# A change to a kernel

A Trainium2 kernel in Tile. Each change is traced through the code before it is run; then its result is given, and at the end why.

## The inputs

From the reference program:

~~~python
D_MODEL = 1024
BATCH = 1
SEQ = 512
DEPTH = 1
CTX_LEN = 256
GRID_W = 64
CHUNK = 64
EPS = 1e-6
GLA_HEADS = 4
GLA_DK = 64
GLA_DV = 128
GLA_INNER = GLA_HEADS * GLA_DV
GLA_RANK = 16
GLA_GATE_NORM = 16.0
SSD_HEADS = 8
SSD_P = 64
SSD_N = 64
SSD_GROUPS = 2
SSD_INNER = SSD_HEADS * SSD_P
SSD_CONV_DIM = SSD_INNER + 2 * SSD_GROUPS * SSD_N
CONV_K = 3
D_MIX = GLA_INNER + SSD_INNER
D_FF = -(-8 * D_MODEL // (3 * 256)) * 256
PROJ_SIZES = (GLA_HEADS * GLA_DK, GLA_HEADS * GLA_DK, GLA_INNER, GLA_INNER, 2 * GLA_RANK,
              SSD_INNER, SSD_CONV_DIM, 2 * SSD_HEADS)
D_IN_PROJ = sum(PROJ_SIZES)
PROJ_SPLITS = tuple(int(s) for s in np.cumsum(PROJ_SIZES)[:-1])
DEPTH_2 = 2
N_BRANCH = 4
BRANCH_WIDTH = 256
HEAD_DIM = 64
N_HEADS = BRANCH_WIDTH // HEAD_DIM
MLA_Q_RANK = 256
MLA_KV_RANK = 128
MLA_NOPE_DIM = 64
MLA_ROPE_DIM = 32
MLA_V_DIM = BRANCH_WIDTH // N_HEADS
ROPE_BASE = 10000.0
CONV_CH = BRANCH_WIDTH
CONV_WIDTH = 31
FORGET_BIAS_INIT = 3.0
TOP_K = 2
def setup_inputs(seed=0):
    out = dict(first_inputs(seed))
    for name, value in second_inputs(seed + 1).items():
        if name != "x":
            out[name + "_2"] = value
    return out
def setup_inputs(seed=0):
    import zlib
    import numpy as np
    out = dict(_drawn_inputs(seed))
    spreads = {}
    factors = {'conv_b': 4.02,
     'gla_bg_f': 2.769,
     'gla_bg_b': 2.969,
     'b_gate_2': 8.0,
     'b_forget_2': 56.232,
     'mla_q_norm_2': 8.0,
     'mla_kv_norm_2': 8.0,
     'conv_b_2': 6.546,
     'conv_ln_g_2': 7.291,
     'conv_ln_b_2': 8.0,
     'b_router_group_2': 4.623,
     'b_router_expert_2': 6.121}
    for name, (base, spread) in spreads.items():
        noise = np.random.default_rng([zlib.crc32(name.encode()), seed]).standard_normal(out[name].shape)
        drawn = base * np.exp(spread * noise) if base else spread * noise
        out[name] = jnp.asarray(drawn.astype(out[name].dtype))
    for name, factor in factors.items():
        out[name] = (out[name] * factor).astype(out[name].dtype)
    return out
~~~

## The kernel

This version passes the check below. Parts that the changes do not touch are left out, as marked.

~~~python
from contextlib import ExitStack
import numpy as np
import concourse.bass as bass
import concourse.tile as tile
from concourse import mybir
F32 = mybir.dt.float32
F32R = mybir.dt.float32r
BF = mybir.dt.bfloat16
I32 = mybir.dt.int32
AF = mybir.ActivationFunctionType
OP = mybir.AluOpType
AX = mybir.AxisListType.X
PSUM = bass.MemoryType.PSUM
DRAM = bass.MemoryType.DRAM
D = 1024
T = 512
TC = 256
TA = T + TC
# ... lines 19 to 24 left out
class Cols:
    def __init__(self):
        self.at = {}
        self.parts = []
        self.n = 0
    def add(self, name, a):
        a = np.ascontiguousarray(a)
        self.at[name] = self.n
        self.parts.append(a)
# ... lines 34 to 41 left out
def pack(i):
    i = {k: np.asarray(v) for k, v in i.items()}
    a = {}
    a["x"] = i["x"].reshape(T, D)
    a["ctx"] = i["ctx"].reshape(TC, D)
# ... lines 47 to 51 left out
    lrdt = np.concatenate([lr, dt], axis=2)
    units = [xbc[:, :, 0:256], xbc[:, :, 256:512], xbc[:, :, 512:768], lrdt, k, v[:, :, :256], v[:, :, 256:], q,
# ... lines 54 to 68 left out
    V = C1
    V.add("bmod", per_part(i["b_mod"][0]))
    V.add("nmix", per_part(i["norm_mix_pre"][0]))
    V.add("nffn", per_part(i["norm_ffn_pre"][0]))
# ... lines 73 to 79 left out
    V = C2
    for l in range(2):
# ... lines 82 to 110 left out
        V.add(f"cg{l}", per_part(g("conv_ln_g")))
# ... lines 112 to 117 left out
    for n, c in enumerate((C0, C1, C2)):
        a[f"cst{n}"] = np.ascontiguousarray(np.concatenate(c.parts, axis=1))
    R = Cols()
# ... lines 121 to 123 left out
    R.add("nmixp", i["norm_mix_post"][0])
    R.add("nffnp", i["norm_ffn_post"][0])
# ... lines 126 to 130 left out
    a["rows"] = np.concatenate(R.parts)
    return a, (C0, C1, C2), R
def consts():
# ... lines 134 to 137 left out
    C0.add("ident", (r == c).astype(f))
# ... lines 139 to 160 left out
class K:
    def __init__(self, tc, aps, out, C, R, dbg=None):
        self.tc, self.nc, self.i, self.out = tc, tc.nc, aps, out
        self.R, self.C, self.dbg = R, C, dbg
        self.ct = {}
        self.es = ExitStack()
        self.cst = self.es.enter_context(tc.tile_pool(name="cst", bufs=1))
        self.wraw = self.es.enter_context(tc.tile_pool(name="wraw", bufs=3))
        self.wsp = self.es.enter_context(tc.tile_pool(name="wsp", bufs=6))
        self.small = self.es.enter_context(tc.tile_pool(name="small", bufs=3))
        self.consts(0, self.cst)
    def dump(self, name, ap):
        if self.dbg is not None and name in self.dbg:
            self.nc.gpsimd.dma_start(self.dbg[name], ap)
# ... lines 175 to 177 left out
    def load(self, name, off, n):
        R = self.wraw.tile([128, 2048], F32, name="R")
        self.nc.sync.dma_start(R[:, :n], self.flat_ap(name, off, 128, n))
        return R
    def row(self, name, off, n, p=128):
        t = self.i["rows"]
# ... lines 184 to 194 left out
    def split(self, ap, n, lo=None):
        nc = self.nc
        H = self.wsp.tile([128, 512], F32R, name="H")
        L = self.wsp.tile([128, 512], F32R, name="L")
        nc.scalar.copy(H[:, :n], ap)
        (lo or nc.vector).tensor_sub(L[:, :n], ap, H[:, :n])
        return H, L
    def mm3(self, out, aH, aL, bH, bL, first, last):
        mm = self.nc.tensor.matmul
        mm(out, aH, bH, start=first, stop=False)
        mm(out, aH, bL, start=False, stop=False)
        mm(out, aL, bH, start=False, stop=last)
    def halves(self, R, kt, w, lo=None):
# ... lines 208 to 210 left out
        for k0 in range(0, kt, hk):
            k1 = min(kt, k0 + hk)
            H, L = self.split(R[:, k0 * w:k1 * w], (k1 - k0) * w, lo and lo[k0 // hk])
            Hv, Lv = (t[:, :(k1 - k0) * w].rearrange("p (k w) -> p k w", w=w) for t in (H, L))
            res += [(Hv[:, k - k0], Lv[:, k - k0]) for k in range(k0, k1)]
        return res
    def o1(self, R, kt, w, cts, toks, alloc, evac, lo=None):
        self.o1_s(self.halves(R, kt, w, lo), kt, cts, toks, alloc, evac)
    def o1_s(self, ks, kt, cts, toks, alloc, evac):
        for ci, (c0, m) in enumerate(cts):
            ps = alloc(ci)
            for k in range(kt):
                H, L = ks[k]
                for (xH, xL), t0, n, o in toks[ci] if isinstance(toks, dict) else toks:
                    self.mm3(ps[:m, o:o + n], H[:, c0:c0 + m], L[:, c0:c0 + m],
                             xH[:, k, t0:t0 + n], xL[:, k, t0:t0 + n], k == 0, k == kt - 1)
            evac(ci, ps)
    def o2a(self, R, kt, w, tts, alloc, evac, lo=None):
        self.o2a_s(self.halves(R, kt, w, lo), kt, tts, alloc, evac, 0, w)
    def o2a_s(self, ks, kt, tts, alloc, evac, c0, n):
        for (xH, xL), t, to in tts:
            ps = alloc(to)
            s = slice(t * 128, t * 128 + 128)
            for k in range(kt):
                H, L = ks[k]
                self.mm3(ps[:, :n], xH[:, k, s], xL[:, k, s], H[:, c0:c0 + n], L[:, c0:c0 + n], k == 0, k == kt - 1)
            evac(to, ps)
    def o2b(self, name, off, kts, xH, xL, kbase, alloc, evac):
        ps = [alloc(tt) for tt in range(4)]
        nk = sum(kts)
        k = 0
        for n in kts:
            R = self.load(name, off, n * 512)
            off += 128 * n * 512
            for H, L in self.halves(R, n, 512):
                for tt in range(4):
                    s = slice(tt * 128, tt * 128 + 128)
                    self.mm3(ps[tt], xH[:, kbase + k, s], xL[:, kbase + k, s], H, L, k == 0, k == nk - 1)
                k += 1
        for tt in range(4):
            evac(tt, ps[tt])
        return off
    def rsqrt(self, y, v, n):
        nc = self.nc
        t = self.small.tile([128, 64], F32, name="rs_t")[:, :n]
        nc.vector.tensor_scalar(y.bitcast(I32), v.bitcast(I32), -0.5, 1597463007.0, op0=OP.mult, op1=OP.add)
        for _ in range(3):
            nc.vector.tensor_mul(t, y, y)
# ... lines 259 to 266 stand in the diff
        p = self.bank()
        Rv = R.rearrange("p (k w) -> p k w", w=256)
# ... lines 269 to 284 stand in the diff
                                 start=True, stop=True)
        u0, n = us[0], len(us)
        b = k.vec("bmod", 2 * u0, 2 * n)[:, :, None].to_broadcast([128, 2 * n, 2])
        nc.vector.tensor_tensor(k.mT[:, 2 * u0:2 * u0 + 2 * n], p[:, :4 * n].rearrange("p (a b) -> p a b", b=2), b, op=OP.add)
    def scale(self, c0, gain, name):
        k = self.k
        s = k.c1p.tile([128, 8, 2], F32, name=name)
# ... lines 292 to 301 stand in the diff
            p = self.bank()
            nc.tensor.matmul(p[:, :256], k.con("selb"), row, start=True, stop=True)
            s = slice(256 * n, 256 * n + 256)
            nc.vector.tensor_tensor(M[:, s], p[:, :256], nb[:, 0], op=OP.add)
            nc.gpsimd.tensor_mul(M[:, s], M[:, s], nb[:, 1])
def block1_start(k):
    tc, nc = k.tc, k.nc
    V, A, G = nc.vector, nc.scalar, nc.gpsimd
# ... lines 310 to 315 left out
    with ExitStack() as es:
        P = lambda name, bufs, **kw: es.enter_context(tc.tile_pool(name=name, bufs=bufs, reuse_waits="tile", **kw))
        pp = P("pp", 2, space=PSUM)
        ps = P("ps", 2, space=PSUM)
        mp, m1 = P("mod", 2), P("mod1", 1)
# ... lines 321 to 326 left out
        xin = [m1.tile([128, D], F32, name=f"xin{t}") for t in range(6)]
        junk = m1.tile([128, D], F32, name="junk")
        ss = m1.tile([128, 6], F32, name="ss")
        rst = m1.tile([128, 6], F32, name="rst")
        def tokens(n):
# ... lines 332 to 335 left out
                A.activation(junk, xin[t], AF.Square, accum_out=ss[:, t:t + 1])
            if ts:
                c = slice(ts[0], ts[1] + 1)
                V.tensor_scalar(ss[:, c], ss[:, c], 1.0 / D, 1e-6, op0=OP.mult, op1=OP.add)
# ... lines 340 to 346 stand in the diff
        for kt in range(8):
            p = pp.tile([128, TA], F32, name="bk2", bufs=3)
            for t in range(6):
                nc.tensor.transpose(p[:, t * 128:t * 128 + 128], xin[t][:, kt * 128:kt * 128 + 128], k.con("ident"))
            h = mp.tile([128, TA], F32, name="h", bufs=3)
            for c, s in enumerate((slice(0, T), slice(T, TA))):
                sc, sh = a1[:, kt, c:c + 1], k.mT[:, kt, c:c + 1]
                if kt % 2:
                    A.activation(h[:, s], p[:, s], AF.Identity, scale=sc, bias=sh)
                else:
                    V.tensor_scalar(h[:, s], p[:, s], sc, sh, op0=OP.mult, op1=OP.add)
            for H, L, s in ((hH, hL, slice(0, T)), (cH, cL, slice(T, TA))):
                A.copy(H[:, kt], h[:, s])
                (G if kt in (1, 4, 6) else V).tensor_sub(L[:, kt], h[:, s], H[:, kt])
    return (hH, hL), (cH, cL)
def block1_mixer(k, hl, hc):
    tc, nc = k.tc, k.nc
    V, A, G = nc.vector, nc.scalar, nc.gpsimd
    mm = nc.tensor.matmul
    i = k.i
# ... lines 367 to 372 stand in the diff
        off = 0
        def nxt(n):
            nonlocal off
            R = k.load("win", off, 8 * n)
            off += 128 * 8 * n
            return R
        xs_tok = one.tile([128, 6, 512], F32, name="xs_tok")
# ... lines 380 to 390 stand in the diff
        dtt, av, cumd, ncm, ecum, etot, wst = (sm(n) for n in ("dtt", "av", "cumd", "ncm", "ecum", "etot", "wst"))
        rw = one.tile([128, 40], F32, name="rw")
        G.dma_start(rw[:, 0:16], k.row("alog", 0, 16))
        G.dma_start(rw[:, 16:32], k.row("dtb", 0, 16))
        G.dma_start(rw[:, 32:40], k.row("dskip", 0, 8))
        V.tensor_scalar(mup, k.con("mnf"), 0.0, None, op0=OP.is_lt)
# ... lines 397 to 403 stand in the diff
            ep = P2("ep", 1)
            wg = ep.tile([32, 512], F32, name="wg")
            G.dma_start(wg, i["wg"])
            rmask = ep.tile([128, TA], F32, name="rmask")
            G.memset(rmask, 1.0)
            G.memset(rmask[:, 0:TA:128], 0.0)
            def conv_ev(ft, p):
# ... lines 411 to 415 left out
                A.copy(xp[:, 1:9, 1:65], p[:, :T].rearrange("p (a b) -> p a b", b=64))
                if ctxp:
                    G.memset(xc[:, 0:258:257], 0.0)
                    A.copy(xc[:, 1:257], p[:, T:])
                acc = t3()
                al = acc[:, :T].rearrange("p (a b) -> p a b", b=64)
                E = V
                w = lambda t: k.vec("convw", 6 * t + ft)
                for t in range(9):
                    src = xp[:, t // 3:t // 3 + 8, t % 3:t % 3 + 64]
                    if t == 0:
                        E.tensor_scalar(al, src, w(t), k.vec("convb", ft), op0=OP.mult, op1=OP.add)
                    else:
                        E.scalar_tensor_tensor(al, src, w(t), al, op0=OP.mult, op1=OP.add)
                if ctxp:
                    for t in range(3):
                        src = xc[:, t:t + 256]
                        if t == 0:
                            E.tensor_scalar(acc[:, T:], src, w(3 + t), k.vec("convb", ft), op0=OP.mult, op1=OP.add)
                        else:
                            E.scalar_tensor_tensor(acc[:, T:], src, w(3 + t), acc[:, T:], op0=OP.mult, op1=OP.add)
# ... lines 437 to 468 stand in the diff
                    w = wg[:, 256 * d + 128 * ft:256 * d + 128 * ft + 128]
                    mm(p[:, :T], w, lrdt[0:32, :T], start=True, stop=True)
                    mm(p[:, T:], w, lrdt[0:32, T:], start=True, stop=True)
                    bg = k.vec("bgb" if d else "bgf", ft)
                    a, m = t3(), t3()
                    A.activation(a, p, AF.Abs, bias=bg)
                    A.activation(a, a, AF.Exp, scale=-1.0)
# ... lines 476 to 478 left out
                    c = cum[:, ft, d]
# ... lines 480 to 483 left out
                    cv = c.rearrange("p (c t) -> p c t", t=128)
                    vi = viol[:, 16 * ft + 8 * d:16 * ft + 8 * d + 8].rearrange("p (a b) -> p a b", b=2)
                    V.tensor_tensor(vi, cv[:, 0:4, 0:128:127], cv[:, 0:4, 64:65].to_broadcast([128, 4, 2]), op=OP.subtract)
# ... lines 487 to 492 stand in the diff
            pv = p[:, :288].rearrange("p (c n) -> p c n", n=48)
            bc = lambda ap: ap[:, None, :].to_broadcast([128, 6, 16])
            tm = t3()
# ... lines 496 to 498 left out
            A.activation(de, de, AF.Exp, scale=-1.0)
# ... lines 500 to 509 left out
            na = one.tile([128, 16], F32, name="na")
            A.activation(na, rw[:, 0:16], AF.Exp)
            V.scalar_tensor_tensor(av, dtt, -1.0, bc(na), op0=OP.mult, op1=OP.mult)
            q = bank()
            mm(q[:, 0:48], k.con("trif"), av[:, :, 0:8], start=True, stop=True)
            mm(q[:, 48:96], k.con("trib"), av[:, :, 8:16], start=True, stop=True)
            mm(q[:, 96:192], k.con("ones"), av.rearrange("p c n -> p (c n)"), start=True, stop=True)
# ... lines 517 to 527 left out
            k.dump("dtt", dtt)
            k.dump("cumd", cumd)
            rt = k.xtp.tile([128, 4, 512], F32, name="rt", tag="cH")
            zt = k.xtp.tile([128, 4, 512], F32, name="zt", tag="cL")
            for u in range(4):
                o = rt if u < 2 else zt
                s = slice(256 * (u % 2), 256 * (u % 2) + 256)
                k.o2a(nxt(256), 8, 256, tts[:4], bank,
# ... lines 536 to 541 stand in the diff
        qe = ar1[:, 2048:4096].rearrange("p (f d c t) -> p f d c t", f=2, d=2, c=4)
        two = P("two", 1)
        sgp = one.tile([128, 2, 8, 256], F32, name="sgp")
        ssp = ar2[:, 0:3072].rearrange("p (n e) -> p n e", n=6)
        G.memset(sgp, 0.0)
        G.memset(ar2[:, 0:3072], 0.0)
        et = one.tile([128, 2, 2, 6], F32, name="et")
        def gla_up(S, new, ft, c, ket, e):
            p = rb()
            mm(p[:, :256], ket, vt[:, c, 256 * ft:256 * ft + 256], start=True, stop=True)
# ... lines 552 to 557 left out
        for ft in range(2):
            q = qT[:, ft].rearrange("p (c t) -> p c t", t=128)
            kk = kT[:, ft].rearrange("p (c t) -> p c t", t=128)
            qf, kf = [None] * 2, [None] * 2
            for d in range(2):
                cv = cum[:, ft, d].rearrange("p (c t) -> p c t", t=128)
                e0 = 127 if d == 0 else 0
                arg = t3p.tile([128, 4, 128], F32, name="t3")
                V.tensor_tensor(arg, cv[:, 0:4], cv[:, 0:4, 64:65].to_broadcast([128, 4, 128]), op=OP.subtract)
                V.tensor_scalar(arg, arg, 480.0, -480.0, op0=OP.min, op1=OP.max)
                qf[d] = two.tile([128, 4, 128], F32, name=f"qf{d}", bufs=1)
                kf[d] = two.tile([128, 4, 128], F32, name=f"kf{d}", bufs=1)
                A.activation(qf[d], arg, AF.Exp, scale=1.0 / 16)
                A.activation(kf[d], arg, AF.Exp, scale=-1.0 / 16)
                V.tensor_mul(qf[d], qf[d], q)
                V.tensor_mul(kf[d], kf[d], kk[:, 0:4])
                A.activation(qe[:, ft, d], cv[:, 0:4], AF.Exp, scale=1.0 / 16)
                G.tensor_mul(qe[:, ft, d], qe[:, ft, d], q)
                A.activation(et[:, ft, d], cv[:, :, e0], AF.Exp, scale=1.0 / 16)
                ke = t3p.tile([128, 6, 128], F32, name="t3")
                V.tensor_tensor(ke, cv, cv[:, :, e0:e0 + 1].to_broadcast([128, 6, 128]), op=OP.subtract)
                A.activation(ke, ke, AF.Exp, scale=-1.0 / 16)
                G.tensor_mul(ke, ke, kk)
                kt = two.tile([128, 5, 128], F32, name="ket")
                l0 = d
                p1, p2 = rb(), rb()
                for n in range(3):
                    nc.tensor.transpose(p1[:, n * 128:n * 128 + 128], ke[:, l0 + n], ident)
                for n in range(2):
                    nc.tensor.transpose(p2[:, n * 128:n * 128 + 128], ke[:, 4 + n], ident)
                A.copy(kt[:, 0:3], p1[:, :384].rearrange("p (c t) -> p c t", t=128))
                A.copy(kt[:, 3:5], p2[:, :256].rearrange("p (c t) -> p c t", t=128))
# ... lines 590 to 599 left out
            for hh in range(2):
                s = slice(64 * hh, 64 * hh + 64)
                pd = [rb(), rb()]
                for d in range(2):
                    for c in range(4):
                        mm(pd[d][:, c * 128:c * 128 + 128], kf[d][s, c], qf[d][s, c], start=True, stop=True)
                pv = [x.rearrange("p (c t) -> p c t", t=128) for x in pd]
                o = att[:, ft, hh]
# ... lines 608 to 613 stand in the diff
        V.reduce_sum(fl, pv[0:1, :32], axis=AX)
        fi = one.tile([1, 1], I32, name="fi")
        V.tensor_copy(fi, fl)
        rv = nc.values_load(fi[0:1, 0:1], min_val=0, max_val=8192)
        with tc.If(rv > 0):
            with tc.For_i(0, 128, 1) as it:
                ci = one.tile([128, 2, 2, 4], F32, name="ci")
                qi = one.tile([128, 2, 4], F32, name="qi")
                mi = one.tile([128, 2], F32, name="mi")
                dy1 = bass.ds(it, 1)
                for ft in range(2):
                    V.tensor_copy(ci[:, ft], cum[:, ft, :, :T].rearrange("p d (c t) -> p d c t", t=128)[:, :, :, dy1]
                                  .rearrange("p d c o -> p d (c o)"))
                    V.tensor_copy(qi[:, ft], qT[:, ft].rearrange("p (c t) -> p c t", t=128)[:, :, dy1]
# ... lines 628 to 630 left out
                for ft in range(2):
                    for c in range(4):
                        pg = rb()
                        qs = two.tile([128, 2], F32, name="qs")
                        V.tensor_scalar(qs, k.con("hm", 2), qi[:, ft, c:c + 1], None, op0=OP.mult)
                        for d in range(2):
                            e = t3p.tile([128, 128], F32, name="t3")
                            V.tensor_scalar(e, cum[:, ft, d, c * 128:c * 128 + 128], ci[:, ft, d, c:c + 1], 0.0,
                                            op0=OP.subtract, op1=OP.max)
                            A.activation(e, e, AF.Exp, scale=-1.0 / 16)
                            V.tensor_mul(e, e, kT[:, ft, c * 128:c * 128 + 128])
                            mm(pg[:, 2 * d:2 * d + 2], e, qs, start=True, stop=True)
                        t1 = two.tile([128, 2], F32, name="gt1")
                        V.tensor_scalar(t1, pg[:, 0:2], mi[:, 0:1], None, op0=OP.mult)
# ... lines 645 to 650 stand in the diff
                            wst[:, c, 8 * d:8 * d + 8][:, :, None].to_broadcast([128, 8, 64]), op=OP.mult)
            p = rb()
            mm(p, b_tok[:, c], xw.rearrange("p h e -> p (h e)"), start=True, stop=True)
            if S is not None:
                G.tensor_tensor(new.rearrange("p (h e) -> p h e", e=64), S.rearrange("p (h e) -> p h e", e=64),
                                etot[:, c, 8 * d:8 * d + 8][:, :, None].to_broadcast([128, 8, 64]), op=OP.mult)
# ... lines 657 to 668 left out
        k.dump("Ss", ssp[:, 1])
        ys = one.tile([128, 4, 6], F32, name="ys")
        junk = one.tile([128, 256], F32, name="jk")
        for c in range(4):
            cur, nx = (c + 1) % 2, c % 2
            cs = slice(c * 128, c * 128 + 128)
            py = ps.tile([128, 512], F32, name="py")
            for ft in range(2):
                o = py[:, 256 * ft:256 * ft + 256]
                mm(o, qe[:, ft, 0, c], sgp[:, ft, c], start=True, stop=False)
                mm(o, qe[:, ft, 1, c], sgp[:, ft, 4 + c], start=False, stop=False)
                for hh in range(2):
                    h = 2 * ft + hh
                    mm(o[:, 128 * hh:128 * hh + 128], att[:, ft, hh, c], vt[:, c, 128 * h:128 * h + 128],
# ... lines 683 to 692 stand in the diff
                for d in range(2):
                    pr = rb()
                    for h in range(4):
                        n = 8 * d + 4 * g + h
                        mm(pr[:, 128 * h:128 * h + 128], av[:, c, n:n + 1].to_broadcast([128, 128]),
                           k.con("trib" if d else "trif"), start=True, stop=True)
                    e = two.tile([128, 4, 128], F32, name=f"qf{d}", bufs=1)
                    for h in range(4):
                        n = 8 * d + 4 * g + h
                        V.scalar_tensor_tensor(e[:, h], pr[:, 128 * h:128 * h + 128], ncm[:, c, n:n + 1],
                                               k.con("mnb" if d else "mnf"), op0=OP.subtract, op1=OP.add)
# ... lines 704 to 710 stand in the diff
            y = t3p.tile([128, 8, 64], F32, name="t3")
            t = t3p.tile([128, 8, 64], F32, name="t3")
            for d in range(2):
                pi = rb()
                mm(pi, cTt[:, cs], (ssp[:, cur] if d == 0 else ssp[:, 2 + c]), start=True, stop=True)
                eb = ecum[:, c, 8 * d:8 * d + 8][:, :, None].to_broadcast([128, 8, 64])
# ... lines 717 to 719 left out
            G.tensor_tensor(t, xs_tok[:, c].rearrange("p (h e) -> p h e", e=64),
                            rw[:, 32:40][:, :, None].to_broadcast([128, 8, 64]), op=OP.mult)
# ... lines 722 to 726 left out
            rs = two.tile([128, 6], F32, name="rsm")
# ... lines 728 to 731 left out
                o = rt[:, c, 128 * h:128 * h + 128]
                V.scalar_tensor_tensor(o, py[:, 128 * h:128 * h + 128], rs[:, h:h + 1], o, op0=OP.mult, op1=OP.mult)
            for g in range(2):
                V.tensor_scalar(zt[:, c, 256 * g:256 * g + 256], y2[:, 256 * g:256 * g + 256], rs[:, 4 + g:5 + g], None,
# ... lines 736 to 741 stand in the diff
        for kt in range(8):
            p = rb()
            src = rt if kt < 4 else zt
            c0 = 128 * (kt % 4)
            for t in range(4):
                nc.tensor.transpose(p[:, 128 * t:128 * t + 128], src[:, t, c0:c0 + 128], ident)
            g = k.vec("gnorm") if kt < 4 else k.vec("snorm", kt - 4)
            A.activation(oH[:, kt], p, AF.Copy, scale=g)
            V.scalar_tensor_tensor(oL[:, kt], p, g, oH[:, kt], op0=OP.mult, op1=OP.subtract)
    return oH, oL
def block1_tail(k, oH, oL):
# ... lines 753 to 770 stand in the diff
            def f(t, p):
                o = y[:, t, 512 * half:512 * half + 512]
                if first:
                    A.copy(o, p)
# ... lines 775 to 779 left out
        def residual(M):
            ss = two.tile([128, 4], F32, name="ss")
            rs = two.tile([128, 4], F32, name="rs")
            V.tensor_tensor(ss, sq[:, :, 0], sq[:, :, 1], op=OP.add)
            V.tensor_scalar(ss, ss, 1.0 / D, 1e-6, op0=OP.mult, op1=OP.add)
            k.rsqrt(rs, ss, 4)
            for t in range(4):
                V.scalar_tensor_tensor(y[:, t], y[:, t], rs[:, t:t + 1], M, op0=OP.mult, op1=OP.mult)
                V.tensor_add(xr[:, t], xr[:, t], y[:, t])
# ... lines 789 to 798 stand in the diff
        sx = one.tile([128, 4, 2], F32, name="sx")
        for t in range(4):
            for h in range(2):
                A.activation(junk, xr[:, t, 512 * h:512 * h + 512], AF.Square, accum_out=sx[:, t, h:h + 1])
        V.tensor_tensor(ss, sx[:, :, 0], sx[:, :, 1], op=OP.add)
        V.tensor_scalar(ss, ss, 1.0 / D, 1e-6, op0=OP.mult, op1=OP.add)
# ... lines 805 to 807 left out
        xa = k.xtp.tile([128, 2, D], F32, name="xa", tag="cH")
        xb = k.xtp.tile([128, 2, D], F32, name="xb", tag="cL")
        xn = [xa[:, 0], xa[:, 1], xb[:, 0], xb[:, 1]]
        for t in range(4):
            G.tensor_scalar(xn[t], xr[:, t], rs[:, t:t + 1], None, op0=OP.mult)
        for kt in range(8):
            p = bank()
            for t in range(4):
                nc.tensor.transpose(p[:, 128 * t:128 * t + 128], xn[t][:, 128 * kt:128 * kt + 128], ident)
            h = two.tile([128, T], F32, name="h")
            V.tensor_scalar(h, p, k.a4[:, kt, 0:1], k.mT[:, 24 + kt, 0:1], op0=OP.mult, op1=OP.add)
            A.copy(fH[:, kt], h)
            V.tensor_sub(fL[:, kt], h, fH[:, kt])
        off = 0
        for s in range(2):
            uH = one.tile([128, 11, T], F32R, name="uH")
            uL = one.tile([128, 11, T], F32R, name="uL")
            for f in range(11):
                R = k.load("wff", (11 * s + f) * 128 * 2048, 2048)
                got = {}
                def ev(ci, p, f=f, got=got):
                    if ci == 0:
                        g = two.tile([128, T], F32, name="sg")
                        A.activation(g, p, AF.Silu)
                        got["g"] = g
                    else:
                        h = two.tile([128, T], F32, name="hh")
                        V.tensor_tensor(h, got["g"], p, op=OP.mult)
                        A.copy(uH[:, f], h)
                        G.tensor_sub(uL[:, f], h, uH[:, f])
# ... lines 838 to 846 stand in the diff
        self.k, self.g, self.b, self.np = k, g, b, np
        self.st = {}
    def half(self, t, h):
        k = self.k
        if t not in self.st:
            self.st[t] = k.small.tile([128, 2, 6], F32, name="bst", bufs=4)
        k.nc.vector.bn_stats(self.st[t][:, h], k.xr[:, t, 512 * h:512 * h + 512])
    def finish(self, t):
        k, nc = self.k, self.k.nc
        V, A, G = nc.vector, nc.scalar, nc.gpsimd
        small = lambda name, n=1: k.small.tile([128, n], F32, name=name, bufs=4)
        mv, v, r, n = small("bmv", 2), small("lnv"), small("lnr"), small("lnn")
        V.bn_aggr(mv, self.st.pop(t))
# ... lines 860 to 862 left out
        for h in range(2):
            x = k.xr[:, t, 512 * h:512 * h + 512]
            A.activation(x, x, AF.Identity, bias=n, scale=r)
            E = G if h and t < self.np else V
            E.tensor_mul(x, x, self.g[h])
            E.tensor_add(x, x, self.b[h])
def rope_tables(k):
    nc = k.nc
    V, A, G = nc.vector, nc.scalar, nc.gpsimd
    cos = k.c2.tile([128, T], F32, name="cos")
    sin = k.c2.tile([128, T], F32, name="sin")
    with k.tc.tile_pool(name="rope", bufs=1, reuse_waits="tile") as p:
        zero = p.tile([128, 512], F32, name="zero")
        G.memset(zero, 0.0)
        for yd in k.yd:
            for n in range(2):
                G.dma_start(yd[T * n:T * n + T].rearrange("(p a) (b d) -> p (a b) d", p=128, d=512),
                            zero[:, None, :].to_broadcast([128, 8, 512]))
# ... lines 881 to 888 left out
        V.tensor_scalar(n, n, 12582912.0, None, op0=OP.subtract)
# ... lines 890 to 900 left out
        V.tensor_scalar(n, a, float(np.pi), None, op0=OP.is_gt)
# ... lines 902 to 905 left out
def transposed_split(k, bank, xH, xL):
    nc = k.nc
    for t in range(4):
        for h in range(2):
            p = bank()
            for c in range(4):
                nc.tensor.transpose(p[:, 128 * c:128 * c + 128], k.xr[:, t, 512 * h + 128 * c:512 * h + 128 * c + 128],
                                    k.con("ident"))
            pv = p.rearrange("p (c t) -> p c t", c=4)
            o = slice(4 * h, 4 * h + 4), slice(128 * t, 128 * t + 128)
            nc.scalar.copy(xH[:, o[0], o[1]], pv)
            nc.vector.tensor_sub(xL[:, o[0], o[1]], pv, xH[:, o[0], o[1]])
def layer_mix(k, l):
    tc, nc = k.tc, k.nc
    V, A, G = nc.vector, nc.scalar, nc.gpsimd
    mm = nc.tensor.matmul
    i, xr = k.i, k.xr
    ident = k.con("ident")
    with ExitStack() as es:
        P = lambda name, bufs, **kw: es.enter_context(tc.tile_pool(name=name, bufs=bufs, reuse_waits="tile", **kw))
        es_a = ExitStack()
        pa = P("pa", 1, space=PSUM)
        bank = lambda *_: pa.tile([128, 512], F32, name="bk", bufs=3)
        pbank = lambda *_: pa.tile([128, 512], F32, name="pj")
        abank = lambda *_: pa.tile([128, 512], F32, name="sc", bufs=2)
        tbank = lambda *_: pa.tile([128, 512], F32, name="pt")
        obank = lambda *_: pa.tile([128, 512], F32, name="ov")
# ... lines 933 to 935 left out
        xtp, s1 = P("xt2", 1, side="right"), P("s1", 1)
# ... lines 937 to 939 left out
        acc, sq = ma[:, 0:2], ma[:, 2:4]
        transposed_split(k, bank, xH, xL)
        x = (xH, xL)
        lat = [(x, 0, T, 0)]
        tts = [(x, t, t) for t in range(4)]
        cts = [(0, 128), (128, 128)]
        off = 0
        def nxt(n):
            nonlocal off
            R = k.load(f"win{l}", off, 8 * n)
            off += 128 * 8 * n
            return R
# ... lines 952 to 958 left out
        V.tensor_copy(idb, ident)
# ... lines 960 to 965 left out
        pA = es_a.enter_context(tc.tile_pool(name="pA", bufs=1, reuse_waits="tile"))
# ... lines 967 to 971 left out
        def cqev(c, n):
            def f(t, p):
                A.copy(ctk[t][:, 256 * c:256 * c + n], p[:, :n])
                A.activation(junk[:, :n], ctk[t][:, 256 * c:256 * c + n], AF.Square, accum_out=css[:, t, c:c + 1])
            return f
        k.o2a(nxt(256), 8, 256, tts, bank, cqev(0, 256), (G, G, G, G))
        G.memset(hp[:, :, 0:30], 0.0)
        for f in range(2):
            got = {}
            def cev(ci, p, f=f, got=got):
                if ci == 0:
                    got["a"] = p
                else:
                    t = mb[:, f]
                    A.activation(t, p, AF.Tanh, scale=0.5)
                    V.scalar_tensor_tensor(hp[:, f, 30:542], t, 1.0, got["a"], op0=OP.add, op1=OP.mult)
            k.o1(nxt(256), 8, 256, cts, lat, bank, cev)
        taps = [(f, t) for t in range(31) for f in range(2)]
        def conv(n):
            while taps and n:
                n -= 1
                f, t = taps.pop(0)
                src, w = hp[:, f, t:t + 512], cw[:, 2 * t + f:2 * t + f + 1]
                if t == 0:
                    V.tensor_scalar(acc[:, f], src, w, k.vec(f"cb{l}", f), op0=OP.mult, op1=OP.add)
                else:
                    V.scalar_tensor_tensor(acc[:, f], src, w, acc[:, f], op0=OP.mult, op1=OP.add)
        R = nxt(196)
        ks = k.halves(R, 8, 196)
        k.o2a_s(ks, 8, tts, bank, cqev(1, 128), 0, 128)
        k.o1_s(ks, 8, [(128, 68)], lat, bank, lambda ci, p: A.copy(krf[:68], p[:68]))
# ... lines 1003 to 1008 left out
        for c in range(3):
            p = tbank()
            for t in range(4):
                nc.tensor.transpose(p[:, 128 * t:128 * t + 128], ctk[t][:, 128 * c:128 * c + 128], ident)
            g = k.vec(f"cn{l}", c)
            A.activation(cH[:, c], p, AF.Copy, scale=g)
            V.scalar_tensor_tensor(cL[:, c], p, g, cH[:, c], op0=OP.mult, op1=OP.subtract)
        def qkv(v):
# ... lines 1017 to 1019 left out
            k.o1(nxt(256), 8, 256, cts, lat, bank, lambda ci, p: A.activation(q[:, ci], p, AF.Copy, scale=0.125))
            conv(10)
            k.o1(nxt(256), 8, 256, cts, lat, bank, lambda ci, p: A.copy(kk[:, ci], p))
            conv(10)
            k.o2a(nxt(256), 8, 256, tts, bank, lambda t, p: A.copy(v[:, t], p[:, :256]))
# ... lines 1025 to 1029 left out
        fa, fm, one = mb[:, 2], mb[:, 3], mb[:, 1]
        bfc = k.vec(f"bf{l}")[fr]
        A.activation(fa[fr], krf[fr], AF.Abs, bias=bfc)
        A.activation(fa[fr], fa[fr], AF.Exp, scale=-1.0)
        A.activation(fa[fr], fa[fr], AF.Ln, bias=1.0)
        V.tensor_scalar(fm[fr], krf[fr], bfc, 0.0, op0=OP.add, op1=OP.min)
        V.tensor_sub(fa[fr], fa[fr], fm[fr])
        G.memset(one[fr], 1.0)
        V.tensor_tensor_scan(fx[fr], one[fr], fa[fr], 0.0, op0=OP.mult, op1=OP.add)
        V.tensor_copy(fx[0:4], fx[fr])
        R = k.load(f"mla{l}", 0, 1536)
# ... lines 1041 to 1048 left out
        def uqev(ci, p):
            if ci < 4:
                A.copy(qh[ci // 2][0:64, ci % 2], p[0:64])
            elif ci == 4:
# ... lines 1053 to 1056 left out
        k.o1_s(uq, 2, [(64 * h, 64) for h in range(4)] + [(256, 128), (384, 128)], cq, bank, uqev)
# ... lines 1058 to 1067 left out
        k.o1_s(uk, 1, [(64 * h, 64) for h in range(4)], [(ckv, 0, T, 0)], bank,
               lambda ci, p: A.copy(kh[ci // 2][0:64, ci % 2], p[0:64]))
        k.o2a_s(uk, 1, [(ckv, t, t) for t in range(4)], bank, lambda t, p: A.copy(mv[:, t], p[:, :256]), 256, 256)
        conv(62)
        es_a.close()
        pB = P("pB", 1)
        et = lambda: pB.tile([128, 512], F32, name="e", bufs=2)
        ut = lambda: pB.tile([128, 512], F32, name="u", bufs=2)
        ptt = lambda: pB.tile([128, 512], F32, name="ptt", bufs=3)
        tgt = lambda: pB.tile([128, 512], F32, name="tg", bufs=8)
        pm = pbank()
        for f in range(2):
            mm(pm, k.con("ones"), acc[:, f], start=f == 0, stop=f == 1)
        for f in range(2):
            V.scalar_tensor_tensor(acc[:, f], pm, -1.0 / 256, acc[:, f], op0=OP.mult, op1=OP.add)
# ... lines 1083 to 1103 left out
        def gates(n):
# ... lines 1105 to 1112 left out
            for d in range(4):
                R = k.load(f"wgt{l}", (4 * b + d) * 128 * 2048, 2048)
                k.o1(R, 8, 256, cts, lat, bank, gev(d))
            return tg
        def branch(n, tg, yH, yL):
# ... lines 1118 to 1127 left out
            for h in range(2):
                R = k.load(f"wbr{l}", (2 * b + h) * 128 * 1024, 1024)
# ... lines 1130 to 1216 left out
        for c in range(4):
            R = k.load(f"wo{l}", c * 128 * 2048, 2048)
            k.o2a(R, 8, 256, [((mH, mL), t, t) for t in range(4)], bank, oev(c))
        k.dump(f"xm{l}", xr)
def layer_moe(k, l):
    tc, nc = k.tc, k.nc
    V, A, G = nc.vector, nc.scalar, nc.gpsimd
    mm = nc.tensor.matmul
    i, xr = k.i, k.xr
    ident = k.con("ident")
    xd, yd = k.xd[l], k.yd[l]
    units = 0
    def raw(src):
# ... lines 1230 to 1232 left out
        R = k.big([2048]) if n < 8 else k.wraw.tile([128, 2048], F32, name="R")
        nc.sync.dma_start(R, src)
        return R
    with ExitStack() as es:
        P = lambda name, bufs, **kw: es.enter_context(tc.tile_pool(name=name, bufs=bufs, reuse_waits="tile", **kw))
        s1 = P("m1", 1)
        pp = P("mps", 1, space=PSUM)
# ... lines 1240 to 1248 left out
        L = k.wsp.tile([128, 512], F32, name="lg", tag="L")[:, :144].rearrange("p (t n) -> p t n", n=36)
# ... lines 1250 to 1283 left out
        M = [rt([4, 32], "M0"), rt([4, 32], "M1")]
# ... lines 1285 to 1320 left out
        for j in range(2):
            R = k.wsp.tile([128, 4, 128], F32, name="Rx", tag="H")
# ... lines 1323 to 1356 left out
        V.tensor_scalar(tid, tid, 1.0, None, op0=OP.add)
# ... lines 1358 to 1362 left out
        V.reduce_sum(gp, gn, axis=AX)
        V.tensor_scalar(m1, m2, 1.0, None, op0=OP.add)
# ... lines 1365 to 1377 left out
        def tables():
            places()
            q = hb()
            for n in range(8):
                j, t = n // 4, n % 4
                R = k.wsp.tile([128, 128], F32, name="Rt", tag="L")
# ... lines 1384 to 1401 left out
        def at(ap):
            E = mybir.EngineType
# ... lines 1404 to 1418 left out
            s = ep.tile([128, 256], F32, name="es")
# ... lines 1420 to 1528 left out
def body(tc, aps, out, C, R, dbg=None):
    k = K(tc, aps, out, C, R, dbg)
    nc = k.nc
    with k.es:
# ... lines 1533 to 1535 left out
        if aps.get("x1") is None:
            with tc.tile_pool(name="xtp", bufs=1) as k.xtp, tc.tile_pool(name="c1", bufs=1) as k.c1p:
# ... lines 1538 to 1541 left out
        else:
            k.xr = k.es.enter_context(tc.tile_pool(name="xrp", bufs=1, side="right", reuse_waits="tile")).tile([128, 4, D], F32, name="xr")
            nc.sync.dma_start(k.xr, aps["x1"].rearrange("(t p) d -> p t d", p=128))
        k.c2 = k.es.enter_context(tc.tile_pool(name="c2", bufs=1, reuse_waits="tile"))
# ... lines 1546 to 1551 left out
        bp = k.es.enter_context(tc.tile_pool(name="big", bufs=8, reuse_waits="tile"))
# ... lines 1553 to 1556 left out
def kernel(**inputs):
# ... lines 1558 to 1562 left out
    for name, a in arrays.items():
        dram[f"in_{name}_dram"] = a
        aps[name] = nc.dram_tensor(f"in_{name}_dram", a.shape, mybir.dt.from_np(a.dtype), kind="ExternalInput").ap()
# ... lines 1566 to 1570 left out
~~~

## The check

Each version is built for the chip and then run in the instruction-level simulator with its race detector on. The run must end, and the outputs must be finite and agree with the reference within bounds. A version can fail by a data race, a semaphore race, a deadlock, NaN or inf, wrong values, a read of memory that it has not written, or a refusal by the build. The simulator fills memory that was never written with NaN and refuses most reads of bytes that still belong to an earlier tile. Tile gives a tile its slot at its first write; tiles of one tag take their slots in the order in which the code first writes them, while other ready work may be reordered; a deadlock over slots is found when the kernel is built.

## Change 1, to the kernel above

~~~diff
--- before.py
+++ after.py
@@ -259,8 +259,8 @@
             nc.vector.scalar_tensor_tensor(t, t, -0.5, v, op0=OP.mult, op1=OP.mult)
             nc.vector.scalar_tensor_tensor(y, t, 1.5, y, op0=OP.add, op1=OP.mult)
 class Mod:
-    def __init__(self, k, pool, bank):
-        self.k, self.mp, self.bank = k, pool, bank
+    def __init__(self, k, bank):
+        self.k, self.bank = k, bank
     def unit(self, u):
         k, nc = self.k, self.k.nc
         R = k.load("wmod", u * 128 * 2048, 2048)
@@ -269,16 +269,17 @@
         for kt in range(8):
             g = kt % 4
             nc.tensor.matmul(p[32 * g:32 * g + 32, :256], k.SC[:, kt, :], Rv[:, kt, :], start=kt < 4, stop=kt >= 4)
-        row = self.mp.tile([128, 256], F32, name="row", bufs=5)
-        nc.vector.tensor_copy(row, p[:, :256])
+        row = k.wsp.tile([128, 512], F32, name="row", tag="H")[:, :256]
+        nc.scalar.copy(row, p[:, :256])
         return row
     def cols(self, us, between=None):
         k, nc = self.k, self.k.nc
-        p, rows = self.bank(), []
+        rows = []
         for n, u in enumerate(us):
             rows.append(self.unit(u))
             if between:
                 between(n)
+        p = self.bank()
         for n, row in enumerate(rows):
             for j in range(2):
                 nc.tensor.matmul(p[:, 4 * n + 2 * j:4 * n + 2 * j + 2], row[:, 128 * j:128 * j + 128], k.con("sel", 2),
@@ -292,10 +293,11 @@
         g = k.vec(gain, 0, 8)[:, :, None].to_broadcast([128, 8, 2])
         k.nc.vector.scalar_tensor_tensor(s, k.mT[:, c0:c0 + 8], 1.0, g, op0=OP.add, op1=OP.mult)
         return s
-    def rowvec(self, us, post, M):
+    def rowvec(self, u0, post, M, n0):
         k, nc = self.k, self.k.nc
-        for n, u in enumerate(us):
-            nb = self.mp.tile([128, 2, 256], F32, name="nb")
+        for n in range(n0, n0 + 2):
+            u = u0 + n
+            nb = k.wsp.tile([128, 2, 256], F32, name="nb", tag="L")
             nc.gpsimd.dma_start(nb[:, 0], k.row("bmod", 256 * u, 256))
             nc.gpsimd.dma_start(nb[:, 1], k.row(post, 256 * n, 256))
             row = self.unit(u)
@@ -340,7 +342,7 @@
                 k.rsqrt(rst[:, c], ss[:, c], 2)
                 A.activation(xin[ts[0]], xin[ts[0]], AF.Copy, scale=rst[:, ts[0]:ts[0] + 1])
                 V.tensor_scalar(xin[ts[1]], xin[ts[1]], rst[:, ts[1]:ts[1] + 1], None, op0=OP.mult)
-        md = Mod(k, mp, lambda: ps.tile([128, 512], F32, name="bk"))
+        md = Mod(k, lambda: ps.tile([128, 512], F32, name="bk"))
         md.cols(list(range(4, 8)), tokens)
         a1 = md.scale(8, "nmix", "a1")
         md.cols(list(range(0, 4)))
@@ -367,6 +369,8 @@
     ident = k.con("ident")
     with ExitStack() as es:
         P = lambda name, bufs, **kw: es.enter_context(tc.tile_pool(name=name, bufs=bufs, reuse_waits="tile", **kw))
+        es_g = ExitStack()
+        gl = es_g.enter_context(tc.tile_pool(name="gl", bufs=1, side="right", reuse_waits="tile"))
         one = P("one", 1)
         t3p = P("t3", 4)
         t3 = lambda: t3p.tile([128, TA], F32, name="t3")
@@ -380,11 +384,11 @@
         b_tok = one.tile([128, 6, 128], F32, name="b_tok")
         bT = one.tile([128, TA], F32, name="bT")
         cTt = one.tile([128, T], F32, name="cTt")
-        lrdt = one.tile([48, TA], F32, name="lrdt")
-        kT = one.tile([128, 2, TA], F32, name="kT")
+        lrdt = gl.tile([48, TA], F32, name="lrdt")
+        kT = gl.tile([128, 2, TA], F32, name="kT")
         vt = one.tile([128, 6, 512], F32, name="vtok")
-        qT = one.tile([128, 2, T], F32, name="qT")
-        cum = one.tile([128, 2, 2, TA], F32, name="cum")
+        qT = gl.tile([128, 2, T], F32, name="qT")
+        cum = gl.tile([128, 2, 2, TA], F32, name="cum")
         viol = one.tile([128, 32], F32, name="viol")
         mup = one.tile([128, 128], I32, name="mup")
         sm = lambda name, n=16: one.tile([128, 6, n], F32, name=name)
@@ -397,7 +401,7 @@
         with ExitStack() as e2:
             P2 = lambda name, bufs, **kw: e2.enter_context(tc.tile_pool(name=name, bufs=bufs, reuse_waits="tile", **kw))
             pp = P2("pp", 2, space=PSUM)
-            ps = P2("ps", 4, space=PSUM)
+            ps = P2("ps", 2, space=PSUM)
             bank = lambda *_: ps.tile([128, 512], F32, name="bk")
             bank2 = lambda *_: pp.tile([128, TA], F32, name="bk2")
             cvp = P2("cv", 2)
@@ -437,32 +441,33 @@
                 if ft == 5:
                     A.activation(cTt, acc[:, :T], AF.Silu)
                     return
-                o = bT if ft == 4 else t3()
+                o = bT if ft == 4 else acc
                 A.activation(o, acc, AF.Silu)
-                q = bank2()
-                for t in range(6):
-                    nc.tensor.transpose(q[:, t * 128:t * 128 + 128], o[:, t * 128:t * 128 + 128], ident)
-                qv = q.rearrange("p (t c) -> p t c", c=128)
-                if ft == 4:
-                    A.copy(b_tok, qv)
-                else:
-                    A.copy(xs_tok[:, :, ft * 128:ft * 128 + 128], qv)
+                pend.append((ft, o))
+            def turn(n):
+                for _ in range(n):
+                    ft, o = pend.pop(0)
+                    q = pp.tile([128, TA], F32, name="tq", bufs=1)
+                    for t in range(6):
+                        nc.tensor.transpose(q[:, t * 128:t * 128 + 128], o[:, t * 128:t * 128 + 128], ident)
+                    A.copy(b_tok if ft == 4 else xs_tok[:, :, ft * 128:ft * 128 + 128], q.rearrange("p (t c) -> p t c", c=128))
+            pend = []
             cts = [(0, 128), (128, 128)]
             lat = (hl, 0, T, 0)
             both = [lat, (hc, 0, TC, T)]
             for u in range(3):
                 k.o1(nxt(256), 8, 256, cts, both if u < 2 else {0: both, 1: [lat]}, bank2,
                      lambda ci, p, u=u: conv_ev(2 * u + ci, p))
+                if u:
+                    turn(2)
+            k.o1(nxt(48), 8, 48, [(0, 48)], both, bank2, lambda ci, p: A.copy(lrdt, p[:48]))
+            k.o1(nxt(256), 8, 256, cts, both, bank2, lambda ci, p: A.copy(kT[:, ci], p))
+            turn(1)
             k.dump("xs_tok", xs_tok)
             k.dump("bT", bT)
-            k.o1(nxt(48), 8, 48, [(0, 48)], both, bank2, lambda ci, p: A.copy(lrdt, p[:48]))
-            k.o1(nxt(256), 8, 256, cts, both, bank2, lambda ci, p: A.copy(kT[:, ci], p))
             tts = [(hl, t, t) for t in range(4)] + [(hc, t, 4 + t) for t in range(2)]
             for u in range(2):
                 k.o2a(nxt(256), 8, 256, tts, bank, lambda t, p, u=u: A.copy(vt[:, t, 256 * u:256 * u + 256], p[:, :256]))
-            k.o1(nxt(256), 8, 256, cts, [lat], bank, lambda ci, p: A.activation(qT[:, ci], p, AF.Copy, scale=0.125))
-            k.dump("kT", kT)
-            k.dump("vt", vt)
             for ft in range(2):
                 for d in range(2):
                     p = bank2()
@@ -487,6 +492,9 @@
                     V.tensor_mul(vi, vi, vi)
                     V.tensor_scalar(vi, vi, 480.0 * 480.0, None, op0=OP.is_gt)
             k.dump("cum0", cum[:, 0])
+            k.o1(nxt(256), 8, 256, cts, [lat], bank, lambda ci, p: A.activation(qT[:, ci], p, AF.Copy, scale=0.125))
+            k.dump("kT", kT)
+            k.dump("vt", vt)
             p = bank()
             for c in range(6):
                 nc.tensor.transpose(p[:, 48 * c:48 * c + 48], lrdt[:, c * 128:c * 128 + 128], ident[:48, :48])
@@ -536,6 +544,7 @@
                       lambda t, p, o=o, s=s: A.activation(o[:, t, s], p[:, :256], AF.Silu))
         ps = P("ps", 1, space=PSUM)
         rb = lambda: ps.tile([128, 512], F32, name="rb", bufs=4)
+        md = Mod(k, lambda: ps.tile([128, 512], F32, name="md"))
         ar1 = k.xtp.tile([128, 4096], F32, name="ar1", tag="xH")
         ar2 = k.xtp.tile([128, 4096], F32, name="ar2", tag="xL")
         att = ar1[:, 0:2048].rearrange("p (f h c t) -> p f h c t", f=2, h=2, c=4)
@@ -608,6 +617,9 @@
                 V.tensor_tensor(o, pv[0], k.con("mgl")[:, None, :].to_broadcast([128, 4, 128]), op=OP.mult)
                 V.copy_predicated(o, mup[:, None, :].to_broadcast([128, 4, 128]), pv[1])
         k.dump("Sg", sgp[:, 0, 0])
+        md.cols(list(range(12, 16)))
+        md.cols(list(range(16, 20)))
+        k.a4 = md.scale(32, "nffn", "a4")
         pv = rb()
         mm(pv[0:1, :32], k.con("ones", 1), viol, start=True, stop=True)
         fl = one.tile([1, 1], F32, name="fl")
@@ -645,6 +657,13 @@
                         V.scalar_tensor_tensor(att[:, ft, :, c, dy1].rearrange("p h o -> p (h o)"),
                                                pg[:, 2:4], mi[:, 1:2], t1, op0=OP.mult, op1=OP.add)
         k.dump("att", att)
+        es_g.close()
+        k.xr = k.es.enter_context(tc.tile_pool(name="xrp", bufs=1, side="right", reuse_waits="tile")).tile([128, 4, D], F32, name="xr")
+        nc.sync.dma_start(k.xr, i["x"].rearrange("(t p) d -> p t d", p=128))
+        k.mpool = ExitStack()
+        mp = k.mpool.enter_context(tc.tile_pool(name="mvec", bufs=1, side="right", reuse_waits="tile"))
+        k.M2 = mp.tile([128, D], F32, name="M2")
+        k.M5 = mp.tile([128, D], F32, name="M5")
         def ssd_up(S, new, d, c):
             xw = two.tile([128, 8, 64], F32, name="xw")
             G.tensor_tensor(xw, xs_tok[:, c].rearrange("p (h e) -> p h e", e=64),
@@ -683,10 +702,10 @@
                        start=False, stop=hh == 1)
             for h in range(4):
                 A.activation(junk[:, :128], py[:, 128 * h:128 * h + 128], AF.Square, accum_out=ys[:, c, h:h + 1])
-            pcg = [ps.tile([128, 128], F32, name=f"pcg{g}") for g in range(2)]
+            pcg = ps.tile([128, 2, 128], F32, name="pcg")
             for g in range(2):
                 r = slice(64 * g, 64 * g + 64)
-                mm(pcg[g], bT[r, cs], cTt[r, cs], start=True, stop=True)
+                mm(pcg[:, g], bT[r, cs], cTt[r, cs], start=True, stop=True)
             psy = ps.tile([128, 512], F32, name="psy")
             for g in range(2):
                 E = []
@@ -704,7 +723,7 @@
                     A.activation(e, e, AF.Exp)
                     E.append(e)
                 G.tensor_add(E[0], E[0], E[1])
-                V.tensor_tensor(E[0], E[0], pcg[g][:, None, :].to_broadcast([128, 4, 128]), op=OP.mult)
+                V.tensor_tensor(E[0], E[0], pcg[:, g:g + 1, :].to_broadcast([128, 4, 128]), op=OP.mult)
                 for h in range(4):
                     hd = 4 * g + h
                     mm(psy[:, 64 * hd:64 * hd + 64], E[0][:, h], xs_tok[:, c, 64 * hd:64 * hd + 64], start=True, stop=True)
@@ -736,6 +755,8 @@
                                 op0=OP.mult)
             if c < 3:
                 ssd_up(ssp[:, cur], ssp[:, nx], 0, c)
+            u0, post, M = (8, "nmixp", k.M2) if c < 2 else (20, "nffnp", k.M5)
+            md.rowvec(u0, post, M, 2 * (c % 2))
         k.dump("o", rt)
         oH = k.xtp.tile([128, 8, T], F32R, name="xH")
         oL = k.xtp.tile([128, 8, T], F32R, name="xL")
@@ -753,18 +774,15 @@
     tc, nc = k.tc, k.nc
     V, A, G = nc.vector, nc.scalar, nc.gpsimd
     i = k.i
-    xr = k.xr = k.es.enter_context(tc.tile_pool(name="xrp", bufs=1, side="right", reuse_waits="tile")).tile([128, 4, D], F32, name="xr")
+    xr = k.xr
     with ExitStack() as es:
+        es.enter_context(k.mpool)
         P = lambda name, bufs, **kw: es.enter_context(tc.tile_pool(name=name, bufs=bufs, reuse_waits="tile", **kw))
         ps = P("ps", 8, space=PSUM)
         one, two = P("one", 1), P("two", 2)
         bank = lambda *_: ps.tile([128, 512], F32, name="bk")
         ident = k.con("ident")
         junk = one.tile([128, 512], F32, name="junk")
-        nc.gpsimd.dma_start(xr, i["x"].rearrange("(t p) d -> p t d", p=128))
-        md = Mod(k, two, bank)
-        M2 = one.tile([128, D], F32, name="M2", tag="M")
-        md.rowvec([8, 9, 10, 11], "nmixp", M2)
         y = one.tile([128, 4, D], F32, name="y")
         sq = one.tile([128, 4, 2], F32, name="sq")
         def evac(half, first=True, last=True):
@@ -789,10 +807,7 @@
         off = 0
         for h in range(2):
             off = k.o2b("wout", off, (4, 4), oH, oL, 0, bank, evac(h))
-        md.cols(list(range(12, 16)))
-        md.cols(list(range(16, 20)))
-        k.a4 = md.scale(32, "nffn", "a4")
-        residual(M2)
+        residual(k.M2)
         k.dump("x1", xr)
         ss = one.tile([128, 4], F32, name="ssf")
         rs = one.tile([128, 4], F32, name="rsf")
@@ -838,9 +853,7 @@
                 k.o1(R, 8, 256, [(0, 128), (128, 128)], [((fH, fL), 0, T, 0)], bank, ev)
             for h in range(2):
                 off = k.o2b("wdn", off, (4, 4, 3), uH, uL, 0, bank, evac(h, s == 0, s == 1))
-        M5 = one.tile([128, D], F32, name="M5", tag="M")
-        md.rowvec([20, 21, 22, 23], "nffnp", M5)
-        residual(M5)
+        residual(k.M5)
         k.dump("xb1", xr)
 class LN:
     def __init__(self, k, g, b, np):
~~~

### Trace

**Step 1. The hunks.**
- H1: `Mod` loses its pool; `row` moves to `wsp` tag `H` (6 slots, shared with `split`), copied by ScalarE; `cols` takes `p` after the units.
- H2: `rowvec` does two units per call; `nb` moves to `wsp` tag `L`.
- H3: `block1_start` uses the new `Mod` signature.
- H4, H5: new right-side pool `gl` holds `lrdt`, `kT`, `qT`, `cum`.
- H6: early PSUM pool `ps` goes from 4 to 2 buffers.
- H7: Silu in place on `acc`; transposes deferred through `pend` and `turn`; new PSUM tag `tq`, one buffer; the `qT` projection is removed here.
- H8: the `qT` projection follows the gate loop.
- H9: `md` gets PSUM tag `md` in the later `ps` pool (1 buffer).
- H10: `cols(12..15)`, `cols(16..19)`, `a4` move into the mixer.
- H11: `gl` closes; `xr` (loaded on the sync queue), `M2`, `M5` are allocated.
- H12, H13: `pcg` becomes one `[128, 2, 128]` PSUM tile.
- H14: `rowvec` is called per chunk.
- H15 to H17: the tail uses `k.xr`, `k.M2`, `k.M5` and closes `mpool`.

**Step 2. PSUM space.** A `[128, 768]` fp32 tile is 3072 B per partition, two banks. Early scope: `bk2` 2×2 = 4, `tq` 2, `bk` 2, total 8 of 8; before it was 4 + 4. Later scope: `rb` 4, `py` 1, `psy` 1, `pcg` 1, `md` 1, total 8; before it was 4 + 1 + 1 + 2. Both fit exactly.

**Step 3. `cols` with one `md` slot.** Unit 12 writes `p`, ScalarE copies it to `row`, the slot frees; likewise 13, 14, 15. Then `p = self.bank()` is written by the selector matmuls and read by the add into `mT`. No two `md` tiles must be live together. Four `row` tiles hold 4 of 6 `H` slots. Their readers wait only on the `md` slot, which the copy of the last row frees. Could `split` tiles hold the slots for ever? Their readers are earlier projection matmuls that do not depend on any of these `row` tiles, so no cycle forms.

**Step 4. `rowvec` indices.** c=0: u0=8, n=0,1, u=8,9, columns 0:512 of `M2`. c=1: n=2,3, u=10,11, columns 512:1024. c=2: u=20,21; c=3: u=22,23 into `M5`. These equal the old `enumerate` pairs, and `post` is read at `256 * n` as before. `nb` is 2×256×4 = 2048 B, the size of an `L` slot. GpSimd's `tensor_mul(M[:, s], M[:, s], nb[:, 1])` touches SBUF only. All 1024 columns are written before `residual`.

**Step 5. `pend` and the four `t3` slots.** u=0 queues acc0, acc1. u=1 queues acc2, acc3: four `t3` tiles live, 4 of 4. `turn(2)` transposes ft 0, 1; these need only `tq`, whose reader is a ScalarE copy, so two slots free. u=2: acc4 is read by Silu into `bT` and freed; acc5 feeds `cTt` and returns early. `pend` is [2, 3, 4]; `turn(2)` pops 2, 3; `turn(1)` pops 4. Five pushes, five pops. The printed loops write `acc[:, :T]` and, under `ctxp`, `acc[:, T:]`. Lines 411 to 415, which allocate `xp` and `xc` and set `ctxp`, are left out. The printed lines never need a fifth slot.

**Step 6. `qT`, `gl`, `xr`, `a4`.** `qT` is written in H8 and first read at `q = qT[:, ft]` further down. The unit list in `pack` puts `q` after the two `v` halves, and no `nxt` call is printed between the old and new place, so the offsets hold. The last printed reads of `cum`, `qT`, `kT` lie in the `tc.If` block, before `es_g.close()`; `lrdt` is last read by the 48-wide transposes. `xr`, `M2`, `M5` take 16 + 4 + 4 KiB per partition against `gl`'s 3 + 6 + 4 + 12 = 25 KiB. Both pools carry `reuse_waits="tile"`, and each new tile is written before it is read. `a4` reads `mT[:, 32:40]`, written by `cols(16..19)` at `2 * u0 = 32`, 8 wide; the tail's `mT[:, 24 + kt]` comes from `cols(12..15)`. The right-side pools open `xrp`, then `mvec`; `mvec` closes first, at the end of the tail.

**Step 7. `pcg`: the two matmuls.** The lines are `r = slice(64 * g, 64 * g + 64)` and `mm(pcg[:, g], bT[r, cs], cTt[r, cs], start=True, stop=True)`.
- g=0: operands at SBUF partitions 0 to 63, K=64, output partitions 0 to 127, bytes 0 to 511.
- g=1: operands at partitions 64 to 127, output partitions 0 to 127, bytes 512 to 1023.

The tile is 1024 B per partition, so both outputs lie in one 2 KiB bank and cover all four quadrants. The second `start=True` clears written-bits only, not data, and neither group accumulates afterwards, so that suspicion closes.

The Trainium skill, "TensorE: Matmul & The Clock Gate", states that the row of a tile position follows the start partition of the operands, and that small-K matmuls in distinct row groups run concurrently, starting a few nanoseconds apart. So g=0 is row tile 0 and g=1 is row tile 64. The Trainium skill, "PSUM — Partial Sum Buffer", states that different row tiles may not access one bank at the same time, that software must synchronise them, and that two such writes of one tiling mode into one bank and quadrant raise the collision error at four or more fp32 columns. Each matmul here writes 128 columns.

Does anything order them? They are adjacent on the TensorE queue. They write disjoint bytes, read disjoint partitions, and no reader of `pcg` stands between them; the VectorE read `pcg[:, g:g + 1, :]` comes after both. Tile gives two TensorE instructions queue order only, and in-order start does not stop the two from overlapping. Any wait for the slot or the inputs is met before g=0 or is independent of g=0's completion. The old line gave `pcg0` and `pcg1` separate tags, hence separate banks; that separation is what the change removes. The conflict arises at c=0 and repeats for c=1, 2, 3.

**Step 8. The read of `pcg`.** `pcg[:, g:g + 1, :]` has shape `[128, 1, 128]` and broadcasts to `[128, 4, 128]`; it is the one PSUM input of the VectorE instruction, which is legal.

**Step 9. Weighing.** Space, slots, indices and first writes close in steps 2 to 6 and 8, with SBUF growth small. The one fault is step 7: two unsynchronised TensorE writes from row tiles 0 and 64 into the single bank of `pcg`, present on every schedule. The forecast is a PSUM bank conflict, reported as a data race at the first chunk.

Verdict before the run: it fails with a data race (chance of passing: 14 in 100).

### Result

The version failed with a data race.

~~~text
PsumBankConflict: PSUM bank conflict (core 0): PE WRITE(pcg_2748) and the earlier PE WRITE(pcg_2748) both use PSUM bank 6, partitions 0-31, and nothing orders them: the earlier instruction is PE instruction #1317 and engine PE is only synchronized with PE instructions through #1279. PSUM collision: two Tensor Engine matmuls from different row tiles (stationary operands at SBUF partitions 0 and 64, tiling mode 64x128) write the same PSUM bank quadrant (partitions 0-127 and 0-127) without ordering. The PE array runs different row tiles of one tiling mode concurrently; on trn2 this is NRT error 1004 (PSUM_COLLISION) at 4 or more fp32 columns per matmul and silently wrong sums at 1-2 columns.
Prior Instruction I-2749 :  PE Matmult wait:S[Activation_49]>=171 out=[dt.float32@pcg_2748_set:[[256, 128], [1, 128]]] in=[dt.float32@cTt_422_set:[[512, 64], [1, 128]], dt.float32@bT_421_set:[[768, 64], [1, 128]]] start_tensor_calc=True stop_tensor_calc=True tile_size=(64, 128) tile_position=(0, 0) 
Current Instruction I-2750 :  PE Matmult out=[dt.float32@pcg_2748_set+128:[[256, 128], [1, 128]]] in=[dt.float32@cTt_422_set+32768:[[512, 64], [1, 128]], dt.float32@bT_421_set+49152:[[768, 64], [1, 128]]] start_tensor_calc=True stop_tensor_calc=True tile_size=(64, 128) tile_position=(64, 0)  update:S[PE_49]+=2
~~~

## Trying a fix

Step 7 found this fault. I-2749 and I-2750 are its g=0 and g=1 matmuls, from SBUF partitions 0 and 64 into PSUM bank 6 of pcg_2748, unordered. The repair must order the writes; all eight banks are taken, so one slot used twice suits.

~~~diff
--- before.py
+++ after.py
@@ -703,10 +703,9 @@
             for h in range(4):
                 A.activation(junk[:, :128], py[:, 128 * h:128 * h + 128], AF.Square, accum_out=ys[:, c, h:h + 1])
-            pcg = ps.tile([128, 2, 128], F32, name="pcg")
+            psy = ps.tile([128, 512], F32, name="psy")
             for g in range(2):
                 r = slice(64 * g, 64 * g + 64)
-                mm(pcg[:, g], bT[r, cs], cTt[r, cs], start=True, stop=True)
-            psy = ps.tile([128, 512], F32, name="psy")
-            for g in range(2):
+                pcg = ps.tile([128, 128], F32, name="pcg")
+                mm(pcg, bT[r, cs], cTt[r, cs], start=True, stop=True)
                 E = []
                 for d in range(2):
@@ -724,5 +723,5 @@
                     E.append(e)
                 G.tensor_add(E[0], E[0], E[1])
-                V.tensor_tensor(E[0], E[0], pcg[:, g:g + 1, :].to_broadcast([128, 4, 128]), op=OP.mult)
+                V.tensor_tensor(E[0], E[0], pcg[:, None, :].to_broadcast([128, 4, 128]), op=OP.mult)
                 for h in range(4):
                     hd = 4 * g + h
~~~

Each g takes a fresh pcg tile from one slot, so the g=1 matmul waits for the VectorE read of g=0, which itself waited for the g=0 matmul. The same holds from chunk to chunk. The bank total stays at 4 + 1 + 1 + 1 + 1 = 8. That read needs only E[0] and the g=0 product, so no slot cycle forms. The main risk is a fault that the stopped run never reached, in rowvec or the tail. Chance of passing: 88 in 100.

The patched version passed the check.

The run confirms the forecast: the conflict is gone, and no fault shows behind it in `rowvec` or the tail; the patched version was not run on a chip. The patch cures the fault, since the g=1 write waits for the VectorE read of g=0. It gives up the overlap of the two matmuls and the merged two-half tile, but keeps `pcg` at one bank. The try says that the repair must order the writes, which is too strong: placing the g=1 product in a tile of the existing `rb` tag would separate the banks without taking a ninth.

## Why change 1 failed

The Trainium skill, "PSUM — Partial Sum Buffer", gives the deciding rule: different row tiles of one tiling mode may not write one bank and quadrant at the same time, and software must order them; disjoint columns do not help. Before the change the separate tags `pcg{g}`, hence separate banks, protected the same matmuls.

A run on a chip would be affected too: each matmul writes 128 columns, past the four at which that page reports error 1004 (not run on a chip here).

The trace in hindsight. Step 7 decided it, and it holds. Step 5 rested on left-out lines for `xp`, `xc` and `ctxp`. Step 6 inferred the weight offsets from the partly printed unit list in `pack`. The patched version differs from the failing one only around `pcg`, so its pass settles steps 3 to 6 for the simulator, and step 2 as well: it keeps the `pcg` tag at one bank, so the later total stays at 8. The message does not name the chunk, but its operand offsets do: I-2749 reads `cTt` and `bT` at offset 0, and I-2750 at 32768 = 64 × 512 and 49152 = 64 × 768, which is partition 64 at column 0, so `cs` starts at 0 and c=0 is shown. The repeats at c=1, 2, 3 are not shown.

To carry over. When a change merges PSUM tiles to save a bank, check the start partitions of the operands of the matmuls that write them. Matmuls from different row tiles of one tiling mode whose outputs share a quadrant need separate banks, or a wait or an explicit drain between them, even with disjoint columns.
